# A change to a kernel

A Trainium2 kernel in Tile for eight cores. Each change is traced through the code before it is run; then its result is given, and at the end why.

## The inputs

From the reference program:

~~~python
D_MODEL = 1024
BATCH = 1
SEQ = 256
DEPTH = 2
N_MIXERS = 2
N_ATTN_LAYERS = (DEPTH + 1) // 2
N_HGRN_LAYERS = DEPTH // 2
DILATED_GROUPS = ((128, 1), (512, 4), (2048, 16))
N_GROUPS = len(DILATED_GROUPS)
ATTN_HEADS = 8
ATTN_HEAD_DIM = D_MODEL // ATTN_HEADS
ATTN_WIDTH = ATTN_HEADS * ATTN_HEAD_DIM
NUM_BUCKETS = 32
MAX_DISTANCE = 2048
HGRN_HEADS = 8
HGRN_KDIM = 128
HGRN_VDIM = D_MODEL // HGRN_HEADS
HGRN_FWD = HGRN_HEADS * HGRN_KDIM
HGRN_CHUNK = 64
FFN_HIDDEN = ((8 * D_MODEL // 3 + 255) // 256) * 256
RMS_EPS = 1e-6
kernel_name = "hybrid_dilated_attn_hgrn2_swiglu_adaln"
_drawn_inputs = setup_float32
def setup_float32(seed: int = 0) -> dict:
    key = jax.random.key(0)
    ks = jax.random.split(key, 20)
    f32 = jnp.float32
    def nrm(k, shape, fan_in, mult=1.0):
        return jax.random.normal(k, shape, f32) * (mult * fan_in ** -0.5)
    def gain(k, shape):
        return 1.0 + 0.05 * jax.random.normal(k, shape, f32)
    return {
        "x": jax.random.normal(ks[0], (BATCH, SEQ, D_MODEL), f32),
        "c": jax.random.normal(ks[1], (BATCH, D_MODEL), f32),
        "rel_bias": 0.5 * jax.random.normal(ks[2], (NUM_BUCKETS, N_GROUPS * ATTN_HEADS), f32),
        "ada_w": nrm(ks[3], (DEPTH, D_MODEL, 6 * D_MODEL), D_MODEL, 0.5),
        "ada_b": 0.02 * jax.random.normal(ks[4], (DEPTH, 6 * D_MODEL), f32),
        "norm_mix": gain(ks[5], (DEPTH, D_MODEL)),
        "norm_ffn": gain(ks[6], (DEPTH, D_MODEL)),
        "attn_w_qkv": nrm(ks[7], (N_ATTN_LAYERS, D_MODEL, N_GROUPS * 3 * ATTN_WIDTH), D_MODEL),
        "attn_w_out": nrm(ks[8], (N_ATTN_LAYERS, ATTN_WIDTH, D_MODEL), ATTN_WIDTH),
        "attn_q_gain": gain(ks[9], (N_ATTN_LAYERS, N_GROUPS, ATTN_HEAD_DIM)),
        "attn_k_gain": gain(ks[10], (N_ATTN_LAYERS, N_GROUPS, ATTN_HEAD_DIM)),
        "hgrn_w_in": nrm(ks[11], (N_HGRN_LAYERS, D_MODEL, 2 * HGRN_FWD + 2 * D_MODEL), D_MODEL),
        "hgrn_w_out": nrm(ks[12], (N_HGRN_LAYERS, D_MODEL, D_MODEL), D_MODEL),
        "hgrn_gnorm": gain(ks[13], (N_HGRN_LAYERS, HGRN_VDIM)),
        "hgrn_lower_bounds": jax.random.normal(ks[14], (DEPTH, HGRN_FWD), f32),
        "ffn_w1": nrm(ks[15], (DEPTH, D_MODEL, FFN_HIDDEN), D_MODEL),
        "ffn_w3": nrm(ks[16], (DEPTH, D_MODEL, FFN_HIDDEN), D_MODEL),
        "ffn_w2": nrm(ks[17], (DEPTH, FFN_HIDDEN, D_MODEL), FFN_HIDDEN),
    }
def setup_float32(seed=0):
    import zlib
    import numpy as np
    out = dict(_drawn_inputs(seed))
    spreads = {}
    factors = {'norm_mix': 4.039,
     'attn_q_gain': 8.0,
     'attn_k_gain': 8.0,
     'hgrn_gnorm': 5.375,
     'hgrn_lower_bounds': 3.429,
     'norm_ffn': 3.932}
    for name, (base, spread) in spreads.items():
        noise = np.random.default_rng([zlib.crc32(name.encode()), seed]).standard_normal(out[name].shape)
        drawn = base * np.exp(spread * noise) if base else spread * noise
        out[name] = __import__('jax').numpy.asarray(drawn.astype(out[name].dtype))
    for name, factor in factors.items():
        out[name] = (out[name] * factor).astype(out[name].dtype)
    return out
def setup_inputs():
    return {k: jnp.asarray(v).astype(jnp.bfloat16) for k, v in setup_float32(0).items()}
~~~

## The kernel

This version passes the check below.

~~~python
import numpy as np
import concourse.bass as bass
from concourse import mybir
BF = mybir.dt.bfloat16
FH = mybir.dt.float16
F32 = mybir.dt.float32
ACT = mybir.ActivationFunctionType
ALU = mybir.AluOpType
AX = mybir.AxisListType
CORES = ("core_a", "core_b", "hbm")
EPS = 1e-6
def input_shard_spec():
    return {
        "norm_ffn": (None, CORES),
        "hgrn_lower_bounds": (None, CORES),
        "attn_w_out": (None, None, CORES),
        "hgrn_w_out": (None, None, CORES),
        "ffn_w1": (None, None, CORES),
        "ffn_w3": (None, None, CORES),
        "ffn_w2": (None, None, CORES),
    }
def t5_bucket(n):
    n = np.asarray(n, dtype=np.int64)
    large = 16 + (np.log(np.maximum(n, 1) / 16) / np.log(2048 / 16) * 16).astype(np.int64)
    return np.where(n < 16, n, np.minimum(large, 31)).astype(np.int32)
def bias_onehot():
    oh = np.zeros((33, 3, 384), np.float32)
    for g, (window, dil) in enumerate(((128, 1), (512, 4), (2048, 16))):
        steps = window // dil
        buckets = t5_bucket(np.arange(steps + 1) * dil)
        for y in range(384):
            d = 255 - y
            if d >= 0 and d % dil == 0 and d // dil <= steps:
                oh[buckets[d // dil], g, y] = 1.0
            else:
                oh[32, g, y] = 1.0
    return oh
def level_masks():
    m = np.zeros((128, 6, 32), np.float32)
    s = np.arange(128)[:, None] % 32
    t = np.arange(32)[None, :]
    m[:, 0, :] = s == t
    for l in range(1, 6):
        h = 1 << (l - 1)
        m[:, l, :] = (s // (2 * h) == t // (2 * h)) & (s % (2 * h) < h) & (t % (2 * h) >= h)
    return m
def kernel(tc, ins, outs):
    import ml_dtypes
    nc = tc.nc
    bf = ml_dtypes.bfloat16
    PE, V, S, G, SP = nc.tensor, nc.vector, nc.scalar, nc.gpsimd, nc.sync
    out = outs[0]
    oh_c = nc.inline_tensor(bias_onehot().astype(bf), name="bias_onehot")
    mask_c = nc.inline_tensor(level_masks().astype(bf), name="level_masks")
    id_c = nc.inline_tensor(np.eye(128, dtype=np.float32).astype(bf), name="identity")
    from contextlib import ExitStack
    with ExitStack() as es:
        sb = es.enter_context(tc.sbuf_pool(name="sb", bufs=1))
        ps = es.enter_context(tc.psum_pool(name="ps", bufs=7))
        psw = es.enter_context(tc.psum_pool(name="psw", bufs=1))
        dr = es.enter_context(tc.tile_pool(name="dr", bufs=1, space=bass.MemoryType.DRAM))
        tmp = es.enter_context(tc.sbuf_pool(name="tmp", bufs=2))
        def T(name, shape, dt=BF, tag=None):
            return sb.tile(shape, dt, name=name, **({"tag": tag} if tag else {}))
        def TT(name, shape, dt=BF):
            return tmp.tile(shape, dt, name=name, tag=name)
        def bank(shape, dt=F32):
            return ps.tile(shape, dt, name="bank", tag="bank")
        recv_m0a = T("recv_m0a", [128, 8, 2], F32)
        recv_m0b = T("recv_m0b", [128, 8, 4], F32)
        recv_m1a = T("recv_m1a", [128, 8, 2], F32)
        recv_m1b = T("recv_m1b", [128, 8, 4], F32)
        recv_o = [[T(f"recv_o{l}{h}", [128, 8, 128], FH) for h in range(2)] for l in range(2)]
        recv_x = [[T(f"recv_x{i}{h}", [128, 8, 128 if h else 130]) for h in range(2)] for i in range(3)]
        recv_s = [[T(f"recv_s{i}{h}", [128, 8, 1], F32) for h in range(2)] for i in range(3)]
        sizes = (128, 128, 96)
        recv_u = [[T(f"recv_u{l}{h}{j}", [n, 8, 128]) for j, n in enumerate(sizes)] for l in range(2) for h in range(2)]
        recv_f = [T(f"recv_f{t}", [128, 1024]) for t in range(2)]
        shared = [recv_m0a, recv_m0b, recv_m1a, recv_m1b, *recv_f]
        for group in (recv_o, recv_x, recv_s, recv_u):
            for pair_ in group:
                shared += pair_
        cc = es.enter_context(
            tc.collective(replica_groups=[list(range(8))], shared_outs=[t[:] for t in shared], sems=len(shared))
        )
        es.enter_context(tc.manual_schedule())
        sems = {id(t): s for t, s in zip(shared, cc.sems)}
        def exchange(dst, src, mode="repeat", pattern="R p f -> S p R f", view=None):
            sem = sems[id(dst)]
            inc = cc.remote_dma_broadcast_einops(dst[:] if view is None else view, src, remote_sem=sem, **{mode: pattern})
            cc.wait_inc(sem, inc, acquire=[dst[:]])
        ident = T("ident", [128, 128])
        vc = T("vc", [8, 128])
        ve = T("ve", [14, 128])
        vb = T("vb", [2, 128])
        mhalf = T("mhalf", [128, 4], F32)
        G.memset(mhalf[:], -0.5)
        wz = T("wz", [128, 512])
        V.memset(wz[:], 0.0)
        w0a = T("w0a", [128, 8, 256], tag="ada_a")
        xt = T("xt", [128, 2, 1024], tag="part")
        relb = T("relb", [33, 24])
        oh = T("oh", [33, 3, 384])
        vl = T("vl", [16, 128])
        ada = ins["ada_w"]
        asrc = [ada[l].rearrange("(k p) n -> p k n", p=128) for l in range(2)]
        S.dma_start(out=vc[:], in_=ins["c"][0].rearrange("(k p) -> k p", p=128))
        S.dma_start(out=ident[:], in_=id_c[:, :])
        for t in range(2):
            S.dma_start(out=xt[:, t], in_=ins["x"][0].rearrange("(t p) d -> p t d", p=128)[:, t])
        pid = SP.partition_id()
        pid_v = V.partition_id()
        for k in range(0, 8, 4):
            SP.dma_start(out=w0a[:, k : k + 4], in_=asrc[0][:, k : k + 4, bass.ds(pid * 256, 256)])
        SP.dma_start(out=vb[:], in_=ins["ada_b"][0][bass.ds(pid * 256, 256)].rearrange("(k p) -> k p", p=128))
        wbank = psw.tile([128, 512], F32, name="wbank")
        def warm(n):
            for _ in range(n):
                PE.matmul(wbank[:], lhsT=wz[:, 0:128], rhs=wz[:], start=True, stop=True)
        G.dma_start(out=ve[0:8, :], in_=ins["norm_mix"][0].rearrange("(k p) -> k p", p=128))
        G.dma_start(out=relb[0:32, :], in_=ins["rel_bias"][:, :])
        G.dma_start(out=oh[:], in_=oh_c[:, :, :])
        G.dma_start(out=ve[8:11, :], in_=ins["attn_q_gain"][0])
        G.dma_start(out=ve[11:14, :], in_=ins["attn_k_gain"][0])
        G.memset(relb[32:33, :], -1e30)
        wq = T("wq", [128, 3, 8, 3, 128], tag="wq")
        wsrc = ins["attn_w_qkv"][0].rearrange("(k p) (g s c) -> g p k s c", p=128, g=3, s=3)
        def load_wq(g, sections):
            step = 2 if g == 0 and sections == (0, 1) else 4
            for k in range(0, 8, step):
                for j in sections:
                    SP.dma_start(out=wq[:, g, k : k + step, j], in_=wsrc[g][:, k : k + step, j, bass.ds(pid * 128, 128)])
        load_wq(0, (0, 1))
        load_wq(1, (0, 1))
        ones_c = T("ones_c", [128, 1])
        G.memset(ones_c[:], 1.0 / 1024)
        epsb = T("epsb", [128, 1], F32)
        G.memset(epsb[:], EPS)
        ones32 = T("ones32", [128, 128], F32)
        G.memset(ones32[:], 1.0)
        warm_pow = T("warm_pow", [128, 2], F32)
        G.tensor_tensor(out=warm_pow[:], in0=ones32[:, 0:2], in1=mhalf[:, 0:2], op=ALU.pow)
        warm_act = T("warm_act", [1, 2], F32)
        S.activation(out=warm_act[:, 1:2], in_=mhalf[0:1, 0:1], func=ACT.Tanh)
        ident16 = T("ident16", [128, 128], FH)
        ident32 = T("ident32", [128, 128], F32)
        V.tensor_copy(ident16[:], ident[:])
        G.tensor_copy(ident32[:], ident[:])
        def transpose_rows(src, n):
            p = bank([128, n], BF)
            PE.transpose(p[:], src[0:n, :], ident[0:n, 0:n])
            return p
        def rsqrt_act(dst, src, n):
            t = TT(f"ms_ln{n}", [128, n], F32)
            S.activation(out=t[:], in_=src, func=ACT.Ln, bias=epsb[:])
            S.activation(out=dst, in_=t[:], func=ACT.Exp, scale=-0.5)
        def rsqrt_eps(dst, src, n=2):
            t = TT(f"ms_eps{n}", [128, n], F32)
            V.tensor_scalar(out=t[:], in0=src, scalar1=EPS, scalar2=None, op0=ALU.add)
            G.tensor_tensor(out=dst, in0=t[:], in1=mhalf[:, 0:n], op=ALU.pow)
        warm(5)
        p = transpose_rows(vc, 8)
        vct = T("vct", [128, 8], F32)
        V.tensor_scalar(out=vct[:], in0=p[:], scalar1=0.5, scalar2=None, op0=ALU.mult)
        tct = T("tct", [128, 8], F32)
        S.activation(out=tct[:], in_=vct[:], func=ACT.Tanh)
        cact = T("cact", [128, 8], FH)
        V.scalar_tensor_tensor(out=cact[:], in0=tct[:], scalar=1.0, in1=vct[:], op0=ALU.add, op1=ALU.mult)
        S.preload_act_table_set("natural_log_exp_and_others")
        def name_of(i):
            return i.ins.name if hasattr(i, "ins") else i.name
        def hold(load, until):
            dep = mybir.DependencyInfo(mybir.DependencyClass.Sync, mybir.DependencyReason.DATA)
            tc.add_manual_dep(load.ins, until, dep, reason="loads behind the exchange")
        def gemv(w, n):
            p = bank([128, n])
            for f in range(n):
                for k in range(8):
                    PE.matmul(p[:, f : f + 1], lhsT=w[:, k, f * 128 : (f + 1) * 128], rhs=cact[:, k : k + 1], start=k == 0, stop=k == 7)
            return p
        def send_mod(p, n, b, name, dst):
            m = T(name, [128, n], F32)
            i = V.tensor_tensor(out=m[:], in0=p[:], in1=b, op=ALU.add)
            exchange(dst, m[:])
            return i
        ssx = T("ssx", [128, 2], F32)
        junk = T("junk", [128, 1024])
        junk_v = T("junk_v", [128, 1024])
        S.activation(out=junk[:], in_=xt[:, 0], func=ACT.Square, scale=1.0 / 32, accum_out=ssx[:, 0:1])
        V.scalar_tensor_tensor(out=junk_v[:], in0=xt[:, 1], scalar=1.0 / 1024, in1=xt[:, 1], op0=ALU.mult, op1=ALU.mult, accum_out=ssx[:, 1:2])
        rsx = T("rsx", [128, 2], F32)
        rsqrt_act(rsx[:], ssx[:], 2)
        relo = T("relo", [33, 3])
        V.tensor_copy(relo[:], relb.rearrange("b (g h) -> b g h", g=3)[:, :, bass.ds(pid_v, 1)].squeeze(2))
        warm(11)
        p = transpose_rows(vb, 2)
        vbt = T("vbt", [128, 2], F32)
        V.tensor_copy(vbt[:], p[:])
        p = gemv(w0a, 2)
        send_mod(p, 2, vbt[:], "m0a", recv_m0a)
        rows = T("rows", [1, 3, 384])
        for g in range(3):
            prow = bank([1, 384])
            PE.matmul(prow[:], lhsT=relo[:, g : g + 1], rhs=oh[:, g], start=True, stop=True)
            S.copy(rows[:, g], prow[:])
        scratch = dr.tile([1, 3, 384], BF, name="scratch")
        SP.dma_start(out=scratch[:], in_=rows[:])
        load_wq(2, (0, 1))
        bias = T("bias", [128, 3, 256])
        sap = scratch[:]
        SP.dma_start(out=bias[:], in_=bass.AP(sap.tensor, sap.offset, [[1, 128], [384, 3], [1, 256]]))
        for g in range(3):
            load_wq(g, (2,))
        xn = T("xn", [128, 2, 1024], FH, tag="am")
        xnT = [bank([128, 2, 256]) for _ in range(4)]
        where = [(2 * (k % 2) + k // 4, k // 2 % 2) for k in range(8)]
        p = transpose_rows(ve, 14)
        for t in range(2):
            V.tensor_scalar(out=xn[:, t], in0=xt[:, t], scalar1=rsx[:, t : t + 1], scalar2=None, op0=ALU.mult)
            for k in range(8):
                b, j = where[k]
                PE.matmul(xnT[b][:, j, t * 128 : (t + 1) * 128], lhsT=xn[:, t, k * 128 : (k + 1) * 128], rhs=ident16[:], start=True, stop=True)
        vet = T("vet", [128, 14], F32)
        V.tensor_copy(vet[:], p[:])
        mod0 = recv_m0a[:].rearrange("p r f -> p (r f)")
        a0 = T("a0", [128, 8], F32)
        V.scalar_tensor_tensor(out=a0[:], in0=mod0[:, 8:16], scalar=1.0, in1=vet[:, 0:8], op0=ALU.add, op1=ALU.mult)
        gains = T("gains", [128, 6], F32)
        V.tensor_scalar(out=gains[:, 0:3], in0=vet[:, 8:11], scalar1=128.0**-0.5, scalar2=None, op0=ALU.mult)
        V.tensor_copy(gains[:, 3:6], vet[:, 11:14])
        G.dma_start(out=vl[0:2, :], in_=ins["norm_ffn"][:, :])
        G.dma_start(out=vl[3:4, :], in_=ins["hgrn_gnorm"][:, :])
        G.dma_start(out=vl[4:6, :], in_=ins["hgrn_lower_bounds"][:, :])
        vrows = [
            (2, ins["norm_mix"][1][bass.ds(pid * 128, 128)].rearrange("(k p) -> k p", p=128)),
            (6, ins["ada_b"][0][bass.ds(pid * 512 + 2048, 512)].rearrange("(k p) -> k p", p=128)),
            (10, ins["ada_b"][1][bass.ds(pid * 256, 256)].rearrange("(k p) -> k p", p=128)),
            (12, ins["ada_b"][1][bass.ds(pid * 512 + 2048, 512)].rearrange("(k p) -> k p", p=128)),
        ]
        for r, src in vrows:
            SP.dma_start(out=vl[r : r + src.shape[0], :], in_=src)
        w0b = T("w0b", [128, 8, 512], tag="ada_b")
        for k in range(0, 8, 2):
            SP.dma_start(out=w0b[:, k : k + 2], in_=asrc[0][:, k : k + 2, bass.ds(pid * 512 + 2048, 512)])
        xo = T("xo", [128, 2, 128])
        V.tensor_copy(xo[:], xt[:, :, bass.ds(pid_v * 128, 128)])
        wo = [T("wo0", [128, 8, 128]), T("wo1", [128, 8, 128])]
        def load_wo(l, nm):
            first = None
            for k in range(0, 8, 2):
                i = SP.dma_start(out=wo[l][:, k : k + 2], in_=ins[nm][0].rearrange("(k p) n -> p k n", p=128)[:, k : k + 2])
                first = first or i
            return first
        load_wo(0, "attn_w_out")
        wf = [T(f"wf{l}", [128, 5632], tag="wq" if l else None) for l in range(2)]
        w1 = [t[:, 0:2816].rearrange("p (k n) -> p k n", k=8) for t in wf]
        w3 = [t[:, 2816:5632].rearrange("p (k n) -> p k n", k=8) for t in wf]
        wA = [T(f"wA{l}", [128, 8, 2, 128]) for l in range(2)]
        wB = [T(f"wB{l}", [96, 8, 128]) for l in range(2)]
        def up(w, k, j):
            if j == 2:
                return w[:, k, 256:352]
            return w[:, k, 0:256].rearrange("p (m two) -> p two m", two=2)[:, j]
        def load_up(l, step, which=(0, 1)):
            first = None
            for e in which:
                w, nm = ((w1, "ffn_w1"), (w3, "ffn_w3"))[e]
                for k in range(0, 8, step):
                    i = SP.dma_start(out=w[l][:, k : k + step], in_=ins[nm][l].rearrange("(k p) n -> p k n", p=128)[:, k : k + step])
                    first = first or i
            return first
        def load_down(l, part, half):
            r = slice(4 * half, 4 * half + 4)
            rows = ins["ffn_w2"][l].rearrange("(r q) n -> q r n", q=352)
            if part == 0:
                return SP.dma_start(out=wA[l][:, r], in_=rows[0:256, r].rearrange("(p j) r n -> p r j n", j=2))
            return SP.dma_start(out=wB[l][:, r], in_=rows[256:352, r])
        load_up(0, 1, (0,))
        w1a = T("w1a", [128, 8, 256], tag="ada_a")
        def load_w1a():
            for k in range(0, 8, 4):
                SP.dma_start(out=w1a[:, k : k + 4], in_=asrc[1][:, k : k + 4, bass.ds(pid * 256, 256)])
        wh = T("wh", [128, 8, 4, 128])
        hsrc = ins["hgrn_w_in"][0].rearrange("(k p) (s c) -> p k s c", p=128, s=4)
        masks = T("masks", [128, 6, 32])
        def load_wh(s, half, until=None, quarter=None):
            k = slice(4 * half, 4 * half + 4) if quarter is None else slice(2 * quarter, 2 * quarter + 2)
            i = SP.dma_start(out=wh[:, k, s], in_=hsrc[:, k, s, bass.ds(pid * 128, 128)])
            if until:
                hold(i, until)
        w1b = T("w1b", [128, 8, 512], tag="ada_b")
        def load_w1b():
            first = None
            for k in range(0, 8, 2):
                i = SP.dma_start(out=w1b[:, k : k + 2], in_=asrc[1][:, k : k + 2, bass.ds(pid * 512 + 2048, 512)])
                first = first or i
            return first
        hT = T("hT", [128, 8, 256], FH, tag="th")
        for k in range(8):
            src = xnT[where[k][0]][:, where[k][1]]
            if k % 2:
                S.activation(out=hT[:, k], in_=src, func=ACT.Identity, scale=a0[:, k : k + 1], bias=mod0[:, k : k + 1])
            else:
                V.tensor_scalar(out=hT[:, k], in0=src, scalar1=a0[:, k : k + 1], scalar2=mod0[:, k : k + 1], op0=ALU.mult, op1=ALU.add)
        zk = [T(f"zk{l}", [128, 256]) for l in range(9)]
        zq = [T(f"zq{l}", [128, 256]) for l in range(9)]
        for l in range(1, 6):
            G.memset(zq[l][:], 0.0)
            if l > 1:
                G.memset(zk[l][:], 0.0)
        amf = T("amf", [128, 2, 128])
        vg = T("vg", [128, 2, 3, 128], FH)
        sc0 = bank([128, 3, 128])
        sc1 = [bank([128, 2, 256]), bank([128, 256])]
        def qk_mm(g, banks, ks=range(8)):
            for k in ks:
                for t in range(2):
                    PE.matmul(banks[t][:], lhsT=hT[:, k, t * 128 : (t + 1) * 128], rhs=wq[:, g, k, 0:2], start=k == 0, stop=k == 7)
        def v_mm(a, b, ts=(0, 1), ks=range(8)):
            for t in ts:
                for k in ks:
                    PE.matmul(vbank[t][:, a:b], lhsT=hT[:, k, t * 128 : (t + 1) * 128], rhs=wq[:, a:b, k, 2], start=k == 0, stop=k == 7)
        def qk_norm(g, banks):
            st = TT("st", [128, 2, 2], F32)
            rq = TT("rq", [128, 2, 2], F32)
            qn = TT("qn", [128, 2, 2, 128], FH)
            for t in range(2):
                for j in range(2):
                    S.activation(out=junk[:, 0:128], in_=banks[t][:, j], func=ACT.Square, scale=128.0**-0.5, accum_out=st[:, t, j : j + 1])
            rsqrt_act(rq[:].rearrange("p t j -> p (t j)"), st[:].rearrange("p t j -> p (t j)"), 4)
            for j in range(2):
                V.tensor_scalar(out=qn[:, 0, j], in0=banks[0][:, j], scalar1=rq[:, 0, j : j + 1], scalar2=None, op0=ALU.mult)
                if g < 2:
                    V.tensor_scalar(out=qn[:, 1, j], in0=banks[1][:, j], scalar1=rq[:, 1, j : j + 1], scalar2=None, op0=ALU.mult)
                else:
                    S.mul(qn[:, 1, j], banks[1][:, j], rq[:, 1, j : j + 1])
            return qn
        flip = T("flip", [128, 128])
        V.tensor_copy(flip[:], bass.AP(ident[:].tensor, ident[:].offset + 127, [ident[:].ap[0], [-1, 128]]))
        def turn(g, qn):
            tp = [bank([128, 2, 128], FH), bank([128, 2, 128], FH)]
            for j in (0, 1):
                for t in range(2):
                    PE.transpose(tp[j][:, t], qn[:, t, j], ident16[:])
            qTn = TT("qTn", [128, 256], FH)
            kTn = TT("kTn", [128, 256], FH)
            if g < 2:
                V.tensor_scalar(out=qTn[:], in0=tp[0][:].rearrange("p t s -> p (t s)"), scalar1=gains[:, g : g + 1], scalar2=None, op0=ALU.mult)
            else:
                S.mul(qTn[:], tp[0][:].rearrange("p t s -> p (t s)"), gains[:, g : g + 1])
            V.tensor_scalar(out=kTn[:], in0=tp[1][:].rearrange("p t s -> p (t s)"), scalar1=gains[:, 3 + g : 4 + g], scalar2=None, op0=ALU.mult)
            return qTn, kTn
        def bias_mm(g):
            s0 = sc0[:, g]
            s1 = sc1[0][:, g] if g < 2 else sc1[1][:]
            PE.matmul(s0, lhsT=flip[:], rhs=bias[:, g, 128:256], start=True, stop=False)
            PE.matmul(s1, lhsT=flip[:], rhs=bias[:, g], start=True, stop=False)
        def scores(g, qTn, kTn):
            s0 = sc0[:, g]
            s1 = sc1[0][:, g] if g < 2 else sc1[1][:]
            PE.matmul(s1, lhsT=qTn[:, 128:256], rhs=kTn[:], start=False, stop=True)
            PE.matmul(s0, lhsT=qTn[:, 0:128], rhs=kTn[:, 0:128], start=False, stop=True)
        nm = T("nm", [128, 4], F32)
        def pair():
            return [bank([128, 2, 128]), bank([128, 2, 128])]
        b0, b1 = pair(), pair()
        qk_mm(0, b0)
        n0 = qk_norm(0, b0)
        qk_mm(1, b1)
        b2 = pair()
        qk_mm(2, b2, range(4))
        t0 = turn(0, n0)
        n1 = qk_norm(1, b1)
        qk_mm(2, b2, range(4, 8))
        bias_mm(0)
        scores(0, *t0)
        t1 = turn(1, n1)
        n2 = qk_norm(2, b2)
        bias_mm(1)
        vbank = [bank([128, 3, 128]), bank([128, 3, 128])]
        v_mm(0, 1, (0,))
        scores(1, *t1)
        V.tensor_reduce(out=nm[:, 2:3], in_=sc1[0][:].rearrange("p g s -> p (g s)"), axis=AX.X, op=ALU.max, negate=True)
        bias_mm(2)
        v_mm(0, 1, (1,))
        t2 = turn(2, n2)
        v_mm(1, 3, (0,), range(2))
        scores(2, *t2)
        v_mm(1, 3, (0,), range(2, 8))
        v_mm(1, 3, (1,))
        p0 = T("p0", [128, 3, 128], FH)
        p1 = T("p1", [128, 3, 256], FH)
        ll = T("ll", [128, 4], F32)
        rl = T("rl", [128, 2], F32)
        dg = T("dg", [128, 2, 128], FH)
        pT0 = T("pT0", [128, 3, 128], FH)
        pT1 = T("pT1", [128, 3, 2, 128], FH)
        oT = [[T(f"oT{l}{h}", [128, 128], FH) for h in range(2)] for l in range(2)]
        def inverse(t):
            V.reciprocal(rl[:, t : t + 1], ll[:, t : t + 1])
            V.tensor_scalar(out=dg[:, t], in0=ident[:], scalar1=rl[:, t : t + 1], scalar2=None, op0=ALU.mult)
        V.tensor_reduce(out=nm[:, 0:1], in_=sc0[:].rearrange("p g s -> p (g s)"), axis=AX.X, op=ALU.max, negate=True)
        S.activation(out=p0[:], in_=sc0[:], func=ACT.Exp, bias=nm[:, 0:1], accum_out=ll[:, 0:1])
        V.tensor_reduce(out=nm[:, 3:4], in_=sc1[1][:], axis=AX.X, op=ALU.max, negate=True)
        V.tensor_tensor(out=nm[:, 1:2], in0=nm[:, 2:3], in1=nm[:, 3:4], op=ALU.min)
        S.activation(out=p1[:, 0:2], in_=sc1[0][:], func=ACT.Exp, bias=nm[:, 1:2], accum_out=ll[:, 2:3])
        S.activation(out=p1[:, 2], in_=sc1[1][:], func=ACT.Exp, bias=nm[:, 1:2], accum_out=ll[:, 3:4])
        inverse(0)
        V.tensor_copy(vg[:, 0], vbank[0][:])
        S.copy(vg[:, 1], vbank[1][:])
        p = transpose_rows(vl, 16)
        vlt = T("vlt", [128, 16], F32)
        b = bank([128, 3, 128])
        for g in range(3):
            PE.matmul(b[:, g], lhsT=p0[:, g], rhs=dg[:, 0], start=True, stop=True)
        warm(2)
        V.tensor_copy(pT0[:], b[:])
        V.tensor_copy(vlt[:], p[:])
        V.tensor_tensor(out=ll[:, 1:2], in0=ll[:, 2:3], in1=ll[:, 3:4], op=ALU.add)
        op = bank([128, 128])
        for g in range(3):
            PE.matmul(op[:], lhsT=vg[:, 0, g], rhs=pT0[:, g], start=g == 0, stop=g == 2)
        V.tensor_copy(oT[0][0][:], op[:])
        exchange(recv_o[0][0], oT[0][0][:])
        inverse(1)
        gm = bank([128, 4])
        def gemv_part(p, w, fs):
            for f in fs:
                for k in range(8):
                    PE.matmul(p[:, f : f + 1], lhsT=w[:, k, f * 128 : (f + 1) * 128], rhs=cact[:, k : k + 1], start=k == 0, stop=k == 7)
        gemv_part(gm, w0b, (0, 1, 2, 3))
        send_mod(gm, 4, vlt[:, 6:10], "m0b", recv_m0b)
        for h in range(2):
            b = bank([128, 3, 128])
            for g in range(3):
                PE.matmul(b[:, g], lhsT=p1[:, g, h * 128 : (h + 1) * 128], rhs=dg[:, 1], start=True, stop=True)
            if h:
                V.tensor_copy(pT1[:, :, h], b[:])
            else:
                S.copy(pT1[:, :, h], b[:])
        p = bank([128, 256], BF)
        for t in range(2):
            PE.transpose(p[:, t * 128 : (t + 1) * 128], xo[:, t], ident[:])
        warm(2)
        xr = T("xr0", [128, 256], F32)
        V.tensor_copy(xr[:], p[:])
        op = bank([128, 128])
        for h in range(2):
            for g in range(3):
                PE.matmul(op[:], lhsT=vg[:, h, g], rhs=pT1[:, g, h], start=g + h == 0, stop=g + h == 3)
        i = V.tensor_copy(oT[0][1][:], op[:])
        exchange(recv_o[0][1], oT[0][1][:])
        hold(load_up(0, 1, (1,)), name_of(i))
        mo0 = T("mo0", [128, 4], F32)
        mo1 = T("mo1", [128, 6], F32)
        def pick(dst, src):
            V.tensor_copy(dst, src[:].rearrange("p r f -> p (r f)").rearrange("p (s r) -> p s r", r=8)[:, :, bass.ds(pid_v, 1)].squeeze(2))
        pick(mo0[:], recv_m0b)
        stages = [
            (mo0[:, 0:1], mo0[:, 2:3], mo0[:, 1:2], vlt[:, 0:1]),
            (mo0[:, 3:4], mo1[:, 1:2], mo1[:, 0:1], vlt[:, 2:3]),
            (mo1[:, 2:3], mo1[:, 4:5], mo1[:, 3:4], vlt[:, 1:2]),
        ]
        HALF = (slice(0, 128), slice(128, 256))
        paid, squared = {}, {}
        def prepare_x(i, xr):
            gate, sc, sh, gain = stages[i]
            a = T(f"a_{i}", [128, 2], F32)
            V.scalar_tensor_tensor(out=a[:, 0:1], in0=sc, scalar=1.0, in1=gain, op0=ALU.add, op1=ALU.mult)
            V.tensor_tensor(out=a[:, 1:2], in0=a[:, 0:1], in1=gate, op=ALU.mult)
            return i, a, xr
        def prepare_pay(i, a, xr):
            gate, sc, sh, gain = stages[i]
            ax = T(f"ax{i}", [128, 256], F32, tag="ax")
            V.tensor_scalar(out=ax[:], in0=xr[:], scalar1=a[:, 0:1], scalar2=None, op0=ALU.mult)
            pay = [T(f"pay{i}{h}", [128, 128 if h else 130]) for h in range(2)]
            V.tensor_copy(pay[0][:, 128:130], sh.to_broadcast([128, 2]))
            xnew = T(f"xnew{i}", [128, 256], F32)
            return gate, a, ax, pay, xr, xnew
        def share_x(i, h, yp, prep, between=lambda: None):
            gate, a, ax, pay, xr, xnew = prep
            paid[i, h] = V.scalar_tensor_tensor(out=pay[h][:, 0:128], in0=yp, scalar=a[:, 1:2], in1=ax[:, HALF[h]], op0=ALU.mult, op1=ALU.add)
            exchange(recv_x[i][h], pay[h][:])
            between()
            V.scalar_tensor_tensor(out=xnew[:, HALF[h]], in0=yp, scalar=gate, in1=xr[:, HALF[h]], op0=ALU.mult, op1=ALU.add)
            sq = TT("sqx", [128, 128])
            squared[i, h] = name_of(S.activation(out=sq[:], in_=xnew[:, HALF[h]], func=ACT.Square))
            return sq
        def share_s(i, h, sq):
            sp = bank([128, 1])
            PE.matmul(sp[:], lhsT=sq[:], rhs=ones_c[:], start=True, stop=True)
            sr = T(f"sr{i}{h}", [128, 1], F32)
            totalled[i, h] = name_of(V.tensor_scalar(out=sr[:], in0=sp[:], scalar1=EPS / 8, scalar2=None, op0=ALU.add))
            exchange(recv_s[i][h], sr[:])
        arrived, totalled = {}, {}
        def rstd_diag(i, h):
            m = TT("rs_m", [128, 1], F32)
            ins_ = V.tensor_reduce(out=m[:], in_=recv_s[i][h][:].rearrange("p r t -> p t r"), axis=AX.X, op=ALU.add)
            arrived[i, h] = name_of(ins_)
            r = TT("rs_r", [128, 1], F32)
            G.tensor_tensor(out=r[:], in0=m[:], in1=mhalf[:, 0:1], op=ALU.pow)
            return r
        def rstd_spread(r):
            d = TT("rs_d", [128, 128], F32)
            S.mul(d[:], ident32[:], r[:])
            return d
        def rstd_row(d, p, rstd, h):
            PE.matmul(p[:, h], lhsT=ones32[:], rhs=d[:], start=True, stop=True)
            S.copy(rstd[:, h], p[:, h])
        def project(i, h, p, w):
            n = 128 if h else 129
            for k in range(8):
                PE.matmul(p[:, 0:n], lhsT=w[k], rhs=recv_x[i][h][:, k, 0:n], start=k == 0, stop=k == 7)
        def out_proj(l, h):
            p = bank([128, 128])
            for k in range(8):
                PE.matmul(p[:], lhsT=wo[l][:, k], rhs=recv_o[l][h][:, k], start=k == 0, stop=k == 7)
            return p
        def ffn(l, i, sq_b, early, mid, late, loads=lambda: None):
            u = [[T(f"u{l}{h}{j}", [n, 128]) for j, n in enumerate(sizes)] for h in range(2)]
            rstd = TT("rstd", [128, 2, 128], F32)
            cc_ = T(f"cc{l}", [128, 3, 2], F32)
            hs = {}
            todo = []
            def proj(h, j, which=(0, 1)):
                n = sizes[j]
                if (h, j) not in hs:
                    hs[h, j] = bank([128, 2, 128 if h else 130])
                for e in which:
                    w = (w1, w3)[e][l]
                    project(i, h, hs[h, j][:n, e], [up(w, k, j) for k in range(8)])
            def flush():
                if todo:
                    h, j, args = todo.pop()
                    i = V.scalar_tensor_tensor(out=u[h][j][:], **args)
                    exchange(recv_u[2 * l + h][j], u[h][j][:])
            def gate_up(h, j):
                n = sizes[j]
                b = hs[h, j]
                t = TT("t13", [128, 2, 128], F32)
                s1 = TT("s1", [128, 128], F32)
                if h == 0:
                    V.tensor_copy(cc_[:n, j], b[:n, :, 128])
                V.tensor_tensor(out=t[:n], in0=b[:n, :, 0:128], in1=rstd[:n, h].unsqueeze(1).to_broadcast([n, 2, 128]), op=ALU.mult)
                S.activation(out=s1[:n], in_=t[:n, 0], func=ACT.Silu, bias=cc_[:n, j, 0:1])
                flush()
                todo.append((h, j, dict(in0=t[:n, 1], scalar=cc_[:n, j, 1:2], in1=s1[:n], op0=ALU.add, op1=ALU.mult)))
            rp = bank([128, 2, 128])
            if l == 0:
                proj(0, 0, (0,))
                share_s(i, 1, sq_b)
                loads()
                d = rstd_spread(rstd_diag(i, 0))
                proj(0, 1, (0,))
                proj(0, 2, (0,))
                proj(0, 0, (1,))
                rstd_row(d, rp, rstd, 0)
                proj(0, 1, (1,))
            else:
                d = rstd_spread(rstd_diag(i, 0))
                proj(0, 0, (0,))
                share_s(i, 1, sq_b)
                proj(0, 0, (1,))
                proj(0, 1, (0,))
                rstd_row(d, rp, rstd, 0)
                proj(0, 1, (1,))
                proj(0, 2, (0,))
            d = rstd_spread(rstd_diag(i, 1))
            gate_up(0, 0)
            proj(0, 2, (1,))
            gate_up(0, 1)
            proj(1, 0, (0,))
            rstd_row(d, rp, rstd, 1)
            proj(1, 0, (1,))
            gate_up(0, 2)
            early()
            proj(1, 1)
            gate_up(1, 0)
            proj(1, 2)
            gate_up(1, 1)
            mid()
            gate_up(1, 2)
            late()
            flush()
        def columns(l, y, t, j):
            n = sizes[j]
            for r in range(8):
                w, u = (wA[l][:, r, j] if j < 2 else wB[l][:, r]), recv_u[2 * l + t][j][:, r]
                PE.matmul(y[:], lhsT=u if l else w, rhs=w if l else u, start=j == r == 0, stop=j == 2 and r == 7)
        prep = prepare_pay(*prepare_x(0, xr))
        sq_a = share_x(0, 0, out_proj(0, 0)[:], prep)
        warm(3)
        y = out_proj(0, 1)
        share_s(0, 0, sq_a)
        sq = share_x(0, 1, y[:], prep)
        lb = T("lb", [128, 8], F32)
        V.tensor_tensor(out=lb[:, 0:1], in0=vlt[:, 4:5], in1=vlt[:, 5:6], op=ALU.max)
        V.tensor_scalar(out=lb[:, 1:3], in0=vlt[:, 4:6], scalar1=lb[:, 0:1], scalar2=None, op0=ALU.subtract)
        S.activation(out=lb[:, 3:5], in_=lb[:, 1:3], func=ACT.Exp)
        S.activation(out=warm_act[:, 1:2], in_=mhalf[0:1, 0:1], func=ACT.Silu)
        xr = prep[-1]
        ya = [bank([128, 128])]
        def mid0():
            columns(0, ya[0], 0, 0)
            pick(mo1[:, 0:2], recv_m1a)
            preps.append(prepare_x(1, xr))
        preps = []
        hb = T("hb", [128, 4], F32)
        def early0():
            V.tensor_tensor(out=lb[:, 5:6], in0=lb[:, 3:4], in1=lb[:, 4:5], op=ALU.add)
            V.reciprocal(lb[:, 6:7], lb[:, 5:6])
            V.tensor_tensor(out=hb[:, 0:1], in0=lb[:, 4:5], in1=lb[:, 6:7], op=ALU.mult)
            V.tensor_scalar(out=hb[:, 1:2], in0=hb[:, 0:1], scalar1=-0.5, scalar2=0.5, op0=ALU.mult, op1=ALU.add)
            V.tensor_tensor(out=hb[:, 2:3], in0=hb[:, 0:1], in1=hb[:, 1:2], op=ALU.add)
            V.tensor_scalar(out=hb[:, 3:4], in0=hb[:, 1:2], scalar1=-1.0, scalar2=None, op0=ALU.mult)
            p = bank([128, 2])
            gemv_part(p, w1a, (0, 1))
            load_wh(1, 0, name_of(send_mod(p, 2, vlt[:, 10:12], "m1a", recv_m1a)))
        def late0():
            preps[0] = prepare_pay(*preps[0])
        def loads0():
            hold(load_down(0, 0, 0), totalled[0, 1])
            load_down(0, 0, 1)
            load_w1a()
            load_down(0, 1, 0)
            load_down(0, 1, 1)
        ffn(0, 0, sq, early0, mid0, late0, loads0)
        prep = preps[0]
        columns(0, ya[0], 0, 1)
        columns(0, ya[0], 0, 2)
        sq = share_x(1, 0, ya[0][:], prep)
        load_wh(1, 1, squared[1, 0])
        load_wh(0, 0, quarter=0)
        ya.append(bank([128, 128]))
        columns(0, ya[1], 1, 0)
        columns(0, ya[1], 1, 1)
        share_s(1, 0, sq)
        warm(2)
        columns(0, ya[1], 1, 2)
        r_a = []
        sq_b = share_x(1, 1, ya[1][:], prep, lambda: r_a.append(rstd_diag(1, 0)))
        load_wh(0, 0, name_of(paid[1, 1]), quarter=1)
        xr = prep[-1]
        suf = T("suf", [128, 256], F32)
        th = T("th", [128, 4, 256], F32, tag="th")
        hc = T("hc", [128, 4], F32)
        kk = T("kk", [128, 256], F32)
        qq = T("qq", [128, 256], F32)
        pre = T("pre", [128, 256], F32)
        pb = [T(f"pb{l}", [128, 256 >> l], F32) for l in range(8)]
        tf = T("tf", [128, 256], F32)
        fb = [T(f"fb{h}", [128, 128], F32) for h in range(2)]
        hrstd = T("hrstd", [128, 2, 128], F32)
        rp = bank([128, 2, 128])
        fq = [bank([128, 2, 130]) for _ in range(2)]
        vg2 = [bank([128, 2, 130]) for _ in range(2)]
        def ph(s, h):
            return fq[h][:, s] if s < 2 else vg2[s - 2][:, h]
        def two(t):
            return t.rearrange("p (h s) -> p h s", h=2)
        def hproj(s, h, ks=range(8)):
            n = 128 if h else 129
            for k in ks:
                PE.matmul(ph(s, h)[:, 0:n], lhsT=wh[:, k, s], rhs=recv_x[1][h][:, k, 0:n], start=k == 0, stop=k == 7)
        def gate_arg(h):
            V.tensor_tensor(out=th[:, 1, HALF[h]], in0=fb[h][:], in1=rp[:, h], op=ALU.mult)
            S.activation(out=tf[:, HALF[h]], in_=th[:, 1, HALF[h]], func=ACT.Tanh, bias=hc[:, 1:2], scale=0.5)
            S.copy(hrstd[:, h], rp[:, h])
        def forget(h):
            c = HALF[h]
            V.tensor_scalar(out=pb[0][:, c], in0=tf[:, c], scalar1=hb[:, 1:2], scalar2=hb[:, 2:3], op0=ALU.mult, op1=ALU.add)
        def keys(h):
            c = HALF[h]
            V.tensor_scalar(out=kk[:, c], in0=tf[:, c], scalar1=hb[:, 3:4], scalar2=hb[:, 1:2], op0=ALU.mult, op1=ALU.add)
        def query_arg(h):
            V.tensor_tensor(out=th[:, 0, HALF[h]], in0=ph(0, h)[:, 0:128], in1=hrstd[:, h], op=ALU.mult)
        def query(h):
            S.activation(out=qq[:, HALF[h]], in_=th[:, 0, HALF[h]], func=ACT.Silu, bias=hc[:, 0:1])
        hproj(1, 0, range(4))
        share_s(1, 1, sq_b)
        hproj(1, 0, range(4, 8))
        d = rstd_spread(r_a[0])
        load_wh(0, 1, squared[1, 1], quarter=2)
        load_wh(0, 1, quarter=3)
        load_wh(2, 0)
        load_wh(2, 1)
        load_wh(3, 0)
        load_wh(3, 1)
        load_w1b()
        SP.dma_start(out=masks[:], in_=mask_c[:, :, :])
        load_wo(1, "hgrn_w_out")
        load_up(1, 2)
        PE.matmul(rp[:, 0], lhsT=ones32[:], rhs=d[:], start=True, stop=True)
        V.tensor_scalar(out=hc[:, 1:2], in0=ph(1, 0)[:, 128:129], scalar1=0.5, scalar2=None, op0=ALU.mult)
        S.copy(fb[0][:], ph(1, 0)[:, 0:128])
        hproj(1, 1)
        S.copy(fb[1][:], ph(1, 1)[:, 0:128])
        r = rstd_diag(1, 1)
        gate_arg(0)
        d = rstd_spread(r)
        forget(0)
        keys(0)
        warm(3)
        PE.matmul(rp[:, 1], lhsT=ones32[:], rhs=d[:], start=True, stop=True)
        hproj(0, 0)
        hproj(0, 1)
        gate_arg(1)
        V.tensor_copy(hc[:, 0:1], ph(0, 0)[:, 128:129])
        query_arg(0)
        query(0)
        forget(1)
        keys(1)
        query_arg(1)
        query(1)
        hproj(2, 0)
        hproj(2, 1)
        G.memset(suf[:], 1.0)
        def values(s):
            V.tensor_copy(hc[:, s : s + 1], ph(s, 0)[:, 128:129])
            V.tensor_tensor(out=two(th[:, s]), in0=vg2[s - 2][:, :, 0:128], in1=hrstd[:], op=ALU.mult)
        S.copy(zq[0][:], qq[:])
        S.copy(zk[0][:], kk[:])
        vT = T("vT", [128, 256])
        vh = T("vh", [128, 2, 128])
        sg = T("sg", [128, 256], F32)
        sgn = T("sgn", [128, 256], F32)
        def half(t, m, second):
            a = t[:]
            return bass.AP(a.tensor, a.offset + (m if second else 0), [a.ap[0], [2 * m, 128 // m], [1, m]])
        def spread(t, first, step, m):
            a = t[:]
            return bass.AP(a.tensor, a.offset + first, [a.ap[0], [step, 128 // m], [0, m]])
        cb = bank([128, 6, 2, 32])
        am = bank([128, 2, 128])
        PE.matmul(am[:], lhsT=wz[:, 0:128], rhs=wz[:, 0:256], start=True, stop=True)
        def onto(o, w, x):
            PE.matmul(o, lhsT=w, rhs=x, start=False, stop=True, skip_group_check=True)
        def small(l):
            k = zk[l if l > 1 else 0]
            for t in range(2):
                for j in range(4):
                    c = slice(t * 128 + 32 * j, t * 128 + 32 * j + 32)
                    PE.matmul(cb[32 * j : 32 * j + 32, l, t], lhsT=k[:, c], rhs=zq[l][:, c], start=True, stop=True, skip_group_check=True)
        small(0)
        for l in range(1, 9):
            m = 1 << (l - 1)
            if l < 7:
                b2 = pb[l - 1][:].rearrange("p (b two) -> p b two", two=2)
                V.tensor_tensor(out=pb[l][:], in0=b2[:, :, 0], in1=b2[:, :, 1], op=ALU.mult)
            if l < 8:
                cur = pre if l > 1 else pb[0]
                if l > 1:
                    V.tensor_tensor(out=half(zq[l], m, True), in0=half(qq, m, True), in1=half(cur, m, True), op=ALU.mult)
                if l > 1:
                    (V if l > 5 else G).tensor_tensor(out=half(zk[l], m, False), in0=half(kk, m, False), in1=half(suf, m, False), op=ALU.mult)
                if l < 7:
                    V.tensor_tensor(out=half(pre, m, True), in0=half(cur, m, True), in1=spread(cur, m - 1, 2 * m, m), op=ALU.mult)
                if l == 1:
                    V.tensor_tensor(out=half(zq[l], m, True), in0=half(qq, m, True), in1=half(cur, m, True), op=ALU.mult)
                    G.tensor_copy(half(pre, m, False), half(pb[0], m, False))
                nxt = spread(pb[l - 1], 1, 2, m)
                if l == 1:
                    G.tensor_copy(half(suf, m, False), nxt)
                elif l < 7:
                    G.tensor_tensor(out=half(suf, m, False), in0=half(suf, m, False), in1=nxt, op=ALU.mult)
                else:
                    G.tensor_tensor(out=suf[:, 0:64], in0=suf[:, 0:64], in1=pb[6][:, 1:2].to_broadcast([128, 64]), op=ALU.mult)
            if l == 2:
                values(2)
                S.activation(out=vT[:], in_=th[:, 2], func=ACT.Identity, bias=hc[:, 2:3])
            if l == 4:
                p = bank([128, 2, 128], BF)
                for t in range(2):
                    PE.transpose(p[:, t], vT[:, t * 128 : (t + 1) * 128], ident[:])
                S.copy(vh[:], p[:])
            if l < 6:
                small(l)
            if l == 3:
                hproj(3, 0)
                hproj(3, 1)
            if l == 5:
                m1b = gemv(w1b, 4)
            if l == 6:
                for t in range(2):
                    for j in (0, 2):
                        c = t * 128 + 32 * j
                        onto(am[32 * j : 32 * j + 32, t, 32 * j + 32 : 32 * j + 64], zk[6][:, c : c + 32], zq[6][:, c + 32 : c + 64])
                cm = T("cm", [128, 6, 2, 32])
                V.tensor_tensor(out=cm[:], in0=cb[:], in1=masks[:].unsqueeze(2).to_broadcast([128, 6, 2, 32]), op=ALU.mult)
            if l == 7:
                for q in range(6):
                    for j in range(4):
                        b = slice(32 * j, 32 * j + 32)
                        onto(am[b, :, b], ident[:, b], cm[:, q])
                for t in range(2):
                    onto(am[0:64, t, 64:128], zk[7][:, t * 128 : t * 128 + 64], zq[7][:, t * 128 + 64 : t * 128 + 128])
                for t in range(2):
                    S.copy(amf[:, t], am[:, t])
                V.tensor_tensor(out=half(pre, m, True), in0=half(pre, m, True), in1=spread(pre, m - 1, 2 * m, m), op=ALU.mult)
            if l == 8:
                V.tensor_tensor(out=zq[l][:, 128:256], in0=qq[:, 128:256], in1=pre[:, 128:256], op=ALU.mult)
                V.tensor_tensor(out=zk[l][:, 0:128], in0=kk[:, 0:128], in1=suf[:, 0:128], op=ALU.mult)
                send_mod(m1b, 4, vlt[:, 12:16], "m1b", recv_m1b)
        op = [bank([128, 128]), bank([128, 128])]
        b = bank([128, 128])
        aoff = T("aoff", [128, 128])
        ost = T("ost", [128, 2], F32)
        orr = T("orr", [128, 2], F32)
        on = T("on", [128, 2, 128], FH)
        def square(t):
            S.activation(out=junk[:, 0:128], in_=op[t][:], func=ACT.Square, scale=128.0**-0.5, accum_out=ost[:, t : t + 1])
            rsqrt_eps(orr[:, t : t + 1], ost[:, t : t + 1], 1)
        gave = []
        def give(t):
            V.tensor_scalar(out=on[:, t], in0=op[t][:], scalar1=orr[:, t : t + 1], scalar2=None, op0=ALU.mult)
            p = bank([128, 128], FH)
            PE.transpose(p[:], on[:, t], ident16[:])
            gave.append(name_of(V.tensor_tensor(out=oT[1][t][:], in0=p[:], in1=sgn[:, HALF[t]], op=ALU.mult)))
            exchange(recv_o[1][t], oT[1][t][:])
        PE.matmul(op[0][:], lhsT=amf[:, 0], rhs=vh[:, 0], start=True, stop=True)
        PE.matmul(b[:], lhsT=zk[8][:, 0:128], rhs=zq[8][:, 128:256], start=True, stop=True)
        warm(1)
        values(3)
        V.tensor_copy(aoff[:], b[:])
        square(0)
        S.activation(out=sg[:], in_=th[:, 3], func=ACT.Silu, bias=hc[:, 3:4])
        PE.matmul(op[1][:], lhsT=amf[:, 1], rhs=vh[:, 1], start=True, stop=False)
        PE.matmul(op[1][:], lhsT=aoff[:], rhs=vh[:, 0], start=False, stop=True)
        square(1)
        S.mul(sgn[:], sg[:], vlt[:, 3:4])
        warm(2)
        give(0)
        warm(2)
        give(1)
        hold(load_down(1, 0, 0), gave[1])
        warm(3)
        pick(mo1[:, 2:6], recv_m1b)
        prep = prepare_pay(*prepare_x(2, xr))
        dgate = T("dgate", [128, 128], F32)
        V.tensor_scalar(out=dgate[:], in0=ident32[:], scalar1=mo1[:, 5:6], scalar2=None, op0=ALU.mult)
        sq_a = share_x(2, 0, out_proj(1, 0)[:], prep)
        y = out_proj(1, 1)
        gate_row = T("gate_row", [128, 128], F32)
        x_rows = T("x_rows", [128, 2, 128], F32)
        pg = bank([128, 128])
        PE.matmul(pg[:], lhsT=ones32[:], rhs=dgate[:], start=True, stop=True)
        warm(1)
        share_s(2, 0, sq_a)
        px = bank([128, 2, 128])
        PE.transpose(px[:, 0], prep[-1][:, 0:128], ident32[:])
        warm(1)
        S.copy(gate_row[:], pg[:])
        sq = share_x(2, 1, y[:], prep)
        xr = prep[-1]
        yb = []
        def mid1():
            hold(load_down(1, 0, 1), totalled[2, 1])
            load_down(1, 1, 0)
            load_down(1, 1, 1)
            yb.append(bank([128, 128]))
            columns(1, yb[0], 0, 0)
        def early1():
            PE.transpose(px[:, 1], xr[:, 128:256], ident32[:])
        ffn(1, 2, sq, early1, mid1, lambda: S.copy(x_rows[:], px[:]))
        yb.append(bank([128, 128]))
        fin = [T(f"fin{t}", [128, 128]) for t in range(2)]
        scaled = [T(f"scaled{t}", [128, 128], F32) for t in range(2)]
        def finish(t):
            V.tensor_tensor(out=scaled[t][:], in0=yb[t][:], in1=gate_row[:], op=ALU.mult)
            V.tensor_tensor(out=fin[t][:], in0=scaled[t][:], in1=x_rows[:, t], op=ALU.add)
            exchange(recv_f[t], fin[t][:], pattern="R p f -> S p (R f)")
            SP.dma_start(out=out[0][t * 128 : (t + 1) * 128], in_=recv_f[t][:])
        columns(1, yb[0], 0, 1)
        columns(1, yb[0], 0, 2)
        finish(0)
        for j in range(3):
            columns(1, yb[1], 1, j)
        finish(1)
~~~

## The check

Each version is built for the chip and then run in the instruction-level simulator with its race detector on. The run must end, and the outputs must be finite and agree with the reference within bounds. A version can fail by a data race, a semaphore race, a deadlock, NaN or inf, wrong values, a read of memory that it has not written, or a refusal by the build. The simulator fills memory that was never written with NaN and refuses most reads of bytes that still belong to an earlier tile. Tile gives a tile its slot at its first write; tiles of one tag take their slots in the order in which the code first writes them, while other ready work may be reordered; a deadlock over slots is found when the kernel is built.

## Change 1, to the kernel above

~~~diff
--- before.py
+++ after.py
@@ -46,13 +46,13 @@
     return m
 def kernel(tc, ins, outs):
     import ml_dtypes
+    from concourse.masks import make_identity
     nc = tc.nc
     bf = ml_dtypes.bfloat16
     PE, V, S, G, SP = nc.tensor, nc.vector, nc.scalar, nc.gpsimd, nc.sync
     out = outs[0]
     oh_c = nc.inline_tensor(bias_onehot().astype(bf), name="bias_onehot")
     mask_c = nc.inline_tensor(level_masks().astype(bf), name="level_masks")
-    id_c = nc.inline_tensor(np.eye(128, dtype=np.float32).astype(bf), name="identity")
     from contextlib import ExitStack
     with ExitStack() as es:
         sb = es.enter_context(tc.sbuf_pool(name="sb", bufs=1))
@@ -105,7 +105,7 @@
         ada = ins["ada_w"]
         asrc = [ada[l].rearrange("(k p) n -> p k n", p=128) for l in range(2)]
         S.dma_start(out=vc[:], in_=ins["c"][0].rearrange("(k p) -> k p", p=128))
-        S.dma_start(out=ident[:], in_=id_c[:, :])
+        make_identity(nc, ident[:])
         for t in range(2):
             S.dma_start(out=xt[:, t], in_=ins["x"][0].rearrange("(t p) d -> p t d", p=128)[:, t])
         pid = SP.partition_id()
@@ -155,9 +155,7 @@
             S.activation(out=t[:], in_=src, func=ACT.Ln, bias=epsb[:])
             S.activation(out=dst, in_=t[:], func=ACT.Exp, scale=-0.5)
         def rsqrt_eps(dst, src, n=2):
-            t = TT(f"ms_eps{n}", [128, n], F32)
-            V.tensor_scalar(out=t[:], in0=src, scalar1=EPS, scalar2=None, op0=ALU.add)
-            G.tensor_tensor(out=dst, in0=t[:], in1=mhalf[:, 0:n], op=ALU.pow)
+            G.scalar_tensor_tensor(out=dst, in0=src, scalar=EPS, in1=mhalf[:, 0:n], op0=ALU.add, op1=ALU.pow)
         warm(5)
         p = transpose_rows(vc, 8)
         vct = T("vct", [128, 8], F32)
@@ -561,9 +559,8 @@
                 proj(0, 0, (0,))
                 share_s(i, 1, sq_b)
                 proj(0, 0, (1,))
-                proj(0, 1, (0,))
+                proj(0, 1)
                 rstd_row(d, rp, rstd, 0)
-                proj(0, 1, (1,))
                 proj(0, 2, (0,))
             d = rstd_spread(rstd_diag(i, 1))
             gate_up(0, 0)
@@ -812,7 +809,10 @@
             rsqrt_eps(orr[:, t : t + 1], ost[:, t : t + 1], 1)
         gave = []
         def give(t):
-            V.tensor_scalar(out=on[:, t], in0=op[t][:], scalar1=orr[:, t : t + 1], scalar2=None, op0=ALU.mult)
+            if t:
+                S.mul(on[:, t], op[t][:], orr[:, t : t + 1])
+            else:
+                V.tensor_scalar(out=on[:, t], in0=op[t][:], scalar1=orr[:, t : t + 1], scalar2=None, op0=ALU.mult)
             p = bank([128, 128], FH)
             PE.transpose(p[:], on[:, t], ident16[:])
             gave.append(name_of(V.tensor_tensor(out=oT[1][t][:], in0=p[:], in1=sgn[:, HALF[t]], op=ALU.mult)))
@@ -833,7 +833,7 @@
         warm(2)
         give(1)
         hold(load_down(1, 0, 0), gave[1])
-        warm(3)
+        warm(2)
         pick(mo1[:, 2:6], recv_m1b)
         prep = prepare_pay(*prepare_x(2, xr))
         dgate = T("dgate", [128, 128], F32)
~~~

### Trace

1. Hunks in order.
 - An import of `make_identity`; the inline constant `id_c` goes.
 - The DMA that filled `ident` on the ScalarE queue becomes `make_identity(nc, ident[:])`. Buffer: `ident`, [128,128] bf16.
 - `rsqrt_eps`: a VectorE add into `ms_eps1` plus a GpSimd pow become one `G.scalar_tensor_tensor`. Buffers `ost`, `mhalf`, `orr`; tag `ms_eps1` goes.
 - `ffn`, l = 1 branch: `proj(0, 1, (1,))` moves ahead of `rstd_row(d, rp, rstd, 0)`. Bank `hs[0,1]`.
 - `give(1)`: the multiply from `op[1]` to `on[:, 1]` moves from VectorE to ScalarE.
 - `warm(3)` becomes `warm(2)` after `give(1)`. Bank `wbank`.

2. Is any use of `id_c` left? The only one printed was `S.dma_start(out=ident[:], in_=id_c[:, :])`, which is replaced. The others, `oh_c` and `mask_c`, stay. No name is left undefined.

3. Who writes `ident` before its first read? The helper's body is not printed, so which instructions it emits cannot be read. It receives `nc`, which is `tc.nc`, so what it emits is traced like every other instruction here, and it is handed the whole [128,128] view. It stands ahead of all readers in program order, among them `V.tensor_copy(ident16[:], ident[:])`, `G.tensor_copy(ident32[:], ident[:])`, `transpose_rows(vc, 8)` with `ident[0:8, 0:8]`, `flip`, and later `dg`, `onto`. Readers on other engines get their waits from the dependency tracking on `ident`. Values 0 and 1 are exact in bf16, so the copies to fp16 and fp32 are unchanged.

4. Could the helper stand behind something that waits on `ident`? Before the call the code issues `G.memset(mhalf[:], -0.5)`, `V.memset(wz[:], 0.0)` and the `vc` DMA. None reads `ident`. If the helper works on GpSimd, the G work right behind it is `ve`, `relb`, `oh` loads and memsets, all independent of it. No cycle arises; the G loads only issue later. The Trainium skill notes that consecutive Pool instructions do not order different Q7 cores; a fill followed by a diagonal write keeps each core on its own 16 partitions, and the consumer `ident32` copy reads partition p to write partition p.

5. `rsqrt_eps` by numbers. Its callers in the printed code are the two in `square(t)`: `rsqrt_eps(orr[:, t : t + 1], ost[:, t : t + 1], 1)`. For t = 0: in0 = `ost[:, 0:1]`, in1 = `mhalf[:, 0:1]`, out = `orr[:, 0:1]`, all [128,1] fp32. Result (ost + 1e-6) ^ -0.5, with in1 holding -0.5. Operand order: op0 acts on in0 and the scalar, op1 then takes that and in1, as in `V.scalar_tensor_tensor(out=cact[:], in0=tct[:], scalar=1.0, in1=vct[:], op0=ALU.add, op1=ALU.mult)`. So the base is ost + eps and the exponent is in1; swapping does not occur.

6. Is it legal for GpSimd? Its operands must not be PSUM: `ost = T("ost", [128, 2], F32)`, `orr` and `mhalf` all come from the `sb` pool, so they are SBUF. `op[t]`, which is PSUM, is read by no G instruction. `ALU.pow` on G already runs in `rstd_diag`, and `add` is plain. Whether the Pool engine takes the two-operator form specifically the Trainium skill does not say; no printed line forbids it. This stays an open builder risk, not a finding.

7. Ordering of `ost`. ScalarE writes `ost[:, 0:1]` through `accum_out`, G reads it: a cross-engine dependency, tracked. For t = 1 ScalarE writes column 1 while G may still read column 0; disjoint columns. The removed VectorE add carried only the wait on ScalarE, which now falls on the G instruction. No other reader relied on `ms_eps1`; its tag had no other printed user.

8. `ffn` move, l = 1. Old PE order: proj(0,0,w1), share_s, proj(0,0,w3), proj(0,1,w1), the rstd matmul, proj(0,1,w3), proj(0,2,w1). New: proj(0,1,w1), proj(0,1,w3), then the rstd matmul. Bank requests: `rp`, then `hs[0,0]`, `sp`, `hs[0,1]`, `hs[0,2]`; `rstd_row` takes none, so the order of first writes over the seven slots is identical.

9. Does the moved group need data not yet there? It reads `recv_x[2][0]` and `w3[1]`. `proj(0, 0, (1,))`, ahead of it, already needs all eight k slices of both; `load_up(1, 2)` issued them long before. So no new wait. The accumulation groups in `hs[0,1]` run one after the other: e = 0 ends at k = 7, then e = 1 starts with its flag, clearing bits in the bank of a finished group whose data stays, as the skill's PSUM page states. That order within the bank is the old one.

10. Does delaying `rstd_row` block something? PE reaches it 8 matmuls later. Its ScalarE copy to `rstd[:, 0]` is needed by `gate_up(0, 0)`, which is coded after. None of those eight matmuls waits on that copy. `rstd_diag(i, 1)` waits on `recv_s[2][1]`, sent by `share_s(i, 1, sq_b)` earlier. No cycle.

11. `give(1)`. `S.mul(on[:, 1], op[1][:], orr[:, 1:2])`: PSUM read, fp16 SBUF output, a [128,1] fp32 SBUF scale; the form already used in `S.mul(qn[:, 1, j], banks[1][:, j], rq[:, 1, j : j + 1])`. Table: that multiply follows the `Silu` for `sg` just as `S.mul(sgn[:], sg[:], vlt[:, 3:4])` does.

12. ScalarE queue there: square(0), Silu into `sg`, square(1), `sgn`, then the new mul. It waits for the G pow of t = 1, which waits for square(1), ahead on the same queue. G has pow(0) then pow(1). No loop. The skill warns that an accumulator output used as the next scale on one engine may be stale; here the scale is `orr` from G, a cross-engine wait.

13. Bank contention on `op[1]`: PE writes both matmuls, ScalarE squares, then ScalarE multiplies. VectorE no longer touches it, so the pair of engines shrinks. `PE.transpose(p[:], on[:, 1], ident16[:])` and the slot's release now wait on ScalarE through tracking. `on[:, 0]` from VectorE and `on[:, 1]` from ScalarE are disjoint.

14. `warm(2)`: one fewer matmul into `wbank`, never read. `hold(load_down(1, 0, 0), gave[1])` still names the VectorE product, unchanged.

15. Weighing: no ordering, slot or value fault was found. The riskiest new access is the GpSimd read of `ost`, kept legal by its SBUF allocation and ordered by the tracked ScalarE write. What remains is builder acceptance of that two-operator Pool instruction and the unprinted helper. The forecast is a pass.

Verdict before the run: it passes the check (chance of passing: 80 in 100).

### Result

The version was refused by the build.

~~~text
ValueError: I-1383: Engine Pool is invalid for TensorScalarPtr instruction. Must be DVE. A scalar_tensor_tensor runs only on the Vector engine (DVE), and the compiler refuses the program. Use nc.vector.scalar_tensor_tensor
~~~

## Trying a fix

Step 6 cleared the operands as SBUF and left open whether Pool takes the two-operator form; the message answers that. `G.scalar_tensor_tensor` in `rsqrt_eps` becomes a TensorScalarPtr instruction on Pool, and this form is accepted only on DVE, so the build stops before any data moves. Change 1 set it off by merging the VectorE add and the GpSimd `pow` into that one call. Every other printed `scalar_tensor_tensor` is issued from `V`, so there is no second place. A repair has to supply (ost + EPS) ** -0.5 in `orr`; to keep the change's aim, it does so without handing the add back to VectorE. Pool already runs `tensor_tensor` with `ALU.pow` in `rstd_diag`. `epsb`, [128, 1] in fp32, already holds EPS, so the add can be a `tensor_tensor` too. Moving the fused call to `V` would put `pow` on an engine where no printed line runs it.

~~~diff
--- before.py
+++ after.py
@@ -156,5 +156,7 @@
             S.activation(out=dst, in_=t[:], func=ACT.Exp, scale=-0.5)
         def rsqrt_eps(dst, src, n=2):
-            G.scalar_tensor_tensor(out=dst, in0=src, scalar=EPS, in1=mhalf[:, 0:n], op0=ALU.add, op1=ALU.pow)
+            t = TT(f"ms_eps{n}", [128, n], F32)
+            G.tensor_tensor(out=t[:], in0=src, in1=epsb[:, 0:n], op=ALU.add)
+            G.tensor_tensor(out=dst, in0=t[:], in1=mhalf[:, 0:n], op=ALU.pow)
         warm(5)
         p = transpose_rows(vc, 8)
~~~

Both Pool instructions are now `tensor_tensor` on fp32 SBUF operands. Both callers pass n = 1, which fits the one column of `epsb`. The tag `ms_eps1` returns with two slots of 32 bytes per partition, as in the passing kernel, and the dependency from add to pow is tracked and stays within each partition. What remains is a second fault behind the refusal, chiefly in the unprinted `make_identity`; the other hunks keep their orders, so a pass is likely. Chance of passing: 87 in 100.

The patched version passed the check.

The pass confirms that the Pool `scalar_tensor_tensor` was all that the build refused; the patched version was not run on a chip. The patch cures the fault for the check. It keeps the add off VectorE but gives up the single fused instruction. The patch leaves the other hunks as change 1 wrote them, the move of `proj(0, 1, (1,))` ahead of `rstd_row` among them. No hunk was tested alone.

## Why change 1 failed

The deciding rule comes from the message: a scalar_tensor_tensor is an instruction for the Vector engine alone, whatever its operators, shapes and memories. Before the change `rsqrt_eps` was safe because it used two instructions, a `V.tensor_scalar` add and a `G.tensor_tensor` pow, each on an engine that takes it.

On a chip. The build refuses this version, so no program exists and nothing reaches a chip.

The trace in hindsight. Step 6 asked the right question but left it open. It checked the operators and memories; the instruction form was named, not checked. `rstd_diag`, its precedent, uses `G.tensor_tensor`, a different instruction.

The printed code gave the warning: every `scalar_tensor_tensor` in the passing kernel is on V, including the `cact` line that step 5 quoted, while G runs only `tensor_tensor`, `tensor_copy`, memsets and DMAs. The old `rsqrt_eps` itself kept the add on V and only the pow on G. The risk deserved more weight than the closing remark of step 15.

Step 4 also argued from "a fill followed by a diagonal write", a guess about an unprinted helper. The patched version keeps `make_identity` and passes, so the guess did no damage. The moves in steps 8 to 14 are kept too. Step 8 reached a true conclusion by a false reason: `rp` gets its slot at its first write, which is the matmul in `rstd_row`, so that call does take a bank. The order of first writes is `hs[0,0]`, `sp`, `hs[0,1]`, `rp`, `hs[0,2]` both before and after the move.

To carry over. When a change fuses a V and a G instruction into one, check that the engine accepts that instruction form, not only each ALU operator and the operands' memories. A `scalar_tensor_tensor` is refused on Pool, although `tensor_tensor` with `ALU.pow` builds there.
